# A change to a kernel

A Trainium2 kernel in Tile. Each change is traced through the code before it is run; then its result is given, and at the end why.

## The inputs

From the reference program:

~~~python
D_MODEL = 1024
BATCH = 1
SEQ = 256
DEPTH = 2
CHUNK = 64
Q_BLOCK = 128
EPS = 1e-6
ROPE_BASE = 10000.0
RET_HEADS = 4
RET_DK = 128
RET_DV = 256
RET_QK = RET_HEADS * RET_DK
RET_V = RET_HEADS * RET_DV
LRU_WIDTH = D_MODEL
LRU_BLOCKS = 8
LRU_BW = LRU_WIDTH // LRU_BLOCKS
CONV_W = 4
LRU_C = 8.0
FOX_HEADS = 8
FOX_DH = 128
FOX_W = FOX_HEADS * FOX_DH
D_FF = 4 * D_MODEL
N_BRANCH = 3
SPLITS = (RET_QK, RET_QK, RET_V, RET_V, LRU_WIDTH, LRU_WIDTH, FOX_W, FOX_W, FOX_W, FOX_HEADS, N_BRANCH * D_MODEL)
D_IN = 2 * RET_QK + 2 * RET_V + 2 * LRU_WIDTH + 3 * FOX_W + FOX_HEADS + N_BRANCH * D_MODEL
kernel_name = 'chunk_causal_hybrid_retention_rglru_fox_block'
_drawn_inputs = setup_inputs
def setup_inputs(seed: int = 0) -> dict:
    key = jax.random.key(seed)
    ks = jax.random.split(key, 28)
    f32 = jnp.float32
    L, D = DEPTH, D_MODEL
    def nrm(k, shape, scale):
        return jax.random.normal(k, shape, f32) * scale
    a0 = jax.random.uniform(ks[14], (L, LRU_WIDTH), f32, 0.9, 0.999)
    s = a0 ** (1.0 / LRU_C)
    lam = jnp.log(s) - jnp.log1p(-s)
    return {
        'x': nrm(ks[0], (BATCH, SEQ, D), 1.0),
        'c': nrm(ks[1], (BATCH, D), 1.0),
        'ada_w': nrm(ks[2], (L, D, 6 * D), D ** -0.5),
        'ada_b': nrm(ks[3], (L, 6 * D), 0.02),
        'norm_pre_mix': 1.0 + nrm(ks[4], (L, D), 0.05),
        'norm_post_mix': 1.0 + nrm(ks[5], (L, D), 0.05),
        'norm_pre_mlp': 1.0 + nrm(ks[6], (L, D), 0.05),
        'norm_post_mlp': 1.0 + nrm(ks[7], (L, D), 0.05),
        'w_in': nrm(ks[8], (L, D, D_IN), D ** -0.5),
        'conv_w': nrm(ks[9], (L, CONV_W, LRU_WIDTH), CONV_W ** -0.5),
        'conv_b': nrm(ks[10], (L, LRU_WIDTH), 0.02),
        'lru_w_a': nrm(ks[11], (L, LRU_BLOCKS, LRU_BW, LRU_BW), LRU_BW ** -0.5),
        'lru_b_a': nrm(ks[12], (L, LRU_WIDTH), 0.02),
        'lru_w_x': nrm(ks[13], (L, LRU_BLOCKS, LRU_BW, LRU_BW), LRU_BW ** -0.5),
        'lru_b_x': nrm(ks[15], (L, LRU_WIDTH), 0.02),
        'lru_lambda': lam,
        'fox_b_f': jax.random.uniform(ks[16], (L, FOX_HEADS), f32, 1.0, 5.0),
        'ret_w_o': nrm(ks[17], (L, RET_V, D), RET_V ** -0.5),
        'lru_w_o': nrm(ks[18], (L, LRU_WIDTH, D), LRU_WIDTH ** -0.5),
        'fox_w_o': nrm(ks[19], (L, FOX_W, D), FOX_W ** -0.5),
        'w_out': nrm(ks[20], (L, D, D), D ** -0.5),
        'mlp_w1': nrm(ks[21], (L, D, D_FF), D ** -0.5),
        'mlp_w2': nrm(ks[22], (L, D_FF, D), D_FF ** -0.5),
    }
def setup_inputs(seed=0):
    import zlib
    import numpy as np
    out = dict(_drawn_inputs(seed))
    spreads = {}
    factors = {'conv_b': 3.109, 'lru_b_a': 34.473, 'lru_b_x': 8.0}
    for name, (base, spread) in spreads.items():
        noise = np.random.default_rng([zlib.crc32(name.encode()), seed]).standard_normal(out[name].shape)
        drawn = base * np.exp(spread * noise) if base else spread * noise
        out[name] = jnp.asarray(drawn.astype(out[name].dtype))
    for name, factor in factors.items():
        out[name] = (out[name] * factor).astype(out[name].dtype)
    return out
~~~

## The kernel

This version passes the check below.

~~~python
import math
from contextlib import ExitStack
import numpy as np
import concourse.bass as bass
import concourse.tile as tile
from concourse import mybir
from concourse._compat import with_exitstack
F32 = mybir.dt.float32
F32R = mybir.dt.float32r
I32 = mybir.dt.int32
BF16 = mybir.dt.bfloat16
AF = mybir.ActivationFunctionType
ALU = mybir.AluOpType
PSUM = bass.MemoryType.PSUM
KH = 4
NRAW = 5
NHL = 4
PL = None
ROW_SLOTS = {('rv', 0): (PL, PL), ('qk', 0): (PL, PL), ('rv', 1): ('T1', 'T2'), ('qk', 1): ('T3', 'T4'),
             ('rv', 2): (PL, PL), ('qk', 2): (PL, PL), ('rv', 3): ('T8', 'T10'), ('qk', 3): ('T5', 'T9')}
SLOTS = {('lru', 0): ('T3', 'T4'),
         ('rv', 0): ('T2', PL), ('rv', 1): (PL, PL), ('rv', 2): (PL, 'T6'), ('rv', 3): ('T9', 'T10'),
         ('w_o', 0): ('T5', 'T6'), ('w_o', 3): ('T8', 'T9'),
         ('w1', 0): ('T10', PL), ('w1', 1): (PL, PL), ('w1', 2): (PL, 'T6'), ('w1', 3): ('T5', 'T8'),
         ('w2', 14): ('T6', 'T9'), ('w2', 15): ('T10', 'T1')}
TRN = 3
TRF = (0, 3)
PIN = True
DEEP = ('w1', 'w2', 'w_f')
SPARE_SLOTS = (PL, PL, PL, PL, 'T6', 'T9', 'T10')
P = 128
D = 1024
KD = D // P
S = 256
L = 2
FF = 4 * D
NH_R = 4
NH_F = 8
C = 256
EPS = 1e-6
QSCALE = 128 ** -0.5
GELU_C = math.sqrt(2.0 / math.pi)
PARTS = {'sh_m': 0, 'sc_m': 1, 'gt_m': 2, 'sh_f': 3, 'sc_f': 4, 'gt_f': 5}
W_IN = {'rq': (0, 512), 'rk': (512, 512), 'rv': (1024, 1024), 'rg': (2048, 1024), 'lx': (3072, 1024),
        'ly': (4096, 1024), 'fq': (5120, 1024), 'fk': (6144, 1024), 'fv': (7168, 1024),
        'g0': (8200, 1024), 'g1': (9224, 1024), 'g2': (10248, 1024)}
FF_OFF = 8192
VEC = {}
_o = 0
for _n, _w in (('ada_b', 48), ('pre_mix', 8), ('post_mix', 8), ('pre_mlp', 8), ('post_mlp', 8), ('conv_w', 32),
               ('conv_b', 8), ('b_a', 8), ('b_x', 8), ('lam', 8), ('b_f', 8)):
    VEC[_n] = (_o, _w)
    _o += _w
NVEC = _o
CON = {}
_o = 0
for _n, _w in (('ident', 128), ('cos', 256), ('sin', 256), ('dec', NH_R * 256), ('mask', 256), ('tri', 256)):
    CON[_n] = (_o, _w)
    _o += _w
NCON = _o
def mix_order(l):
    first = 'g0 g0 g0 lx g0 lx g1 lx g1 lx lru' if l == 0 else \
            'rv rv rv rv rq rk g0 rq rk g0 lx g0 lx g0 lx g1 lx lru g1'
    rest = 'rg rg rg rg g1 w_r w_r w_r w_r g1 ly ly ly ly fq w_l w_l w_l w_l fv fv fv fv fq fq fq fk fk fk fk g2 g2 g2 ' \
           'g2 w_f w_f w_f w_f w_o w_o w_o w_o'
    order = first.split() + rest.split()
    return [(n, order[:i].count(n)) for i, n in enumerate(order)]
def mlp_order():
    w1 = lambda g: [('w1', 4 * g + c) for c in range(4)]
    w2 = lambda g: [('w2', 4 * g + c) for c in range(4)]
    return w1(0) + w1(1) + w2(0) + w1(2) + w2(1) + w1(3) + w2(2) + w2(3)
def wide(name, cix):
    return name in ('rv', 'w_o', 'w2') or (name == 'w1' and cix < 4)
def weight_order():
    order = [o for c in range(4) for o in (('ada', 0, 'sc_m', c), ('ada', 0, 'sh_m', c), ('rows', 0, 'rv', c),
                                           ('rows', 0, 'qk', c))]
    def spread(l, gem, ada, lo, hi):
        at = [lo + (hi - lo) * i // max(len(ada), 1) for i in range(len(ada))]
        for i, (n, c) in enumerate(gem):
            order.append(('gemm', l, n, c))
            while at and at[0] <= i:
                at.pop(0)
                order.append(ada.pop(0))
        assert not ada
    for l in range(L):
        n = len(mix_order(l))
        spread(l, mix_order(l), [('ada', l, p, c) for p in ('gt_m', 'sc_f', 'sh_f') for c in range(4)], n - 25, n - 8)
        parts = [(l, 'gt_f')] + ([(l + 1, 'sc_m'), (l + 1, 'sh_m')] if l + 1 < L else [])
        spread(l, mlp_order(), [('ada',) + p + (c,) for p in parts for c in range(4)], 5, 25)
    return order
ORDER = weight_order()
@with_exitstack
def trunk_kernel(ctx, tc, x, c, vec, con, ffw, wts, out):
    nc = tc.nc
    cpool = ctx.enter_context(tc.tile_pool(name="cpool", bufs=1))
    wp = ctx.enter_context(tc.tile_pool(name="wp", bufs=2))
    up = ctx.enter_context(tc.tile_pool(name="up", bufs=1))
    tp = ctx.enter_context(tc.tile_pool(name="tp", bufs=2))
    sp = ctx.enter_context(tc.tile_pool(name="sp", bufs=2))
    pg = ctx.enter_context(tc.tile_pool(name="pg", bufs=2, space=PSUM))
    pa = ctx.enter_context(tc.tile_pool(name="pa", bufs=4, space=PSUM))
    dp = ctx.enter_context(tc.tile_pool(name="dp", bufs=2, space=bass.MemoryType.DRAM))
    pz = ctx.enter_context(tc.tile_pool(name="pz", bufs=2, space=PSUM))
    V, A, T = nc.vector, nc.scalar, nc.tensor
    csb = cpool.tile([P, NCON], F32, name="csb")
    vsb = cpool.tile([P, L, NVEC], F32, name="vsb")
    sir = cpool.tile([P, D], F32, name="sir")
    xs = cpool.tile([P, 2, D], F32, name="xs")
    ccol = sp.tile([P, KD], F32, name="ccol")
    nc.sync.dma_start(ccol, c)
    nc.sync.dma_start(csb[:, :P], con[:, :P])
    for t in range(2):
        nc.sync.dma_start(xs[:, t, :], x[t])
    nc.sync.dma_start(vsb, vec)
    def cn(name):
        o, w = CON[name]
        return csb[:, o:o + w]
    def vc(l, name):
        o, w = VEC[name]
        return vsb[:, l, o:o + w]
    ident = cn('ident')
    ones = cpool.tile([P, P], F32, name="ones")
    V.memset(ones, 1.0)
    col1 = cpool.tile([P, 1], F32, name="col1")
    V.memset(col1, 1.0)
    mhalf = cpool.tile([P, 8], F32, name="mhalf")
    V.memset(mhalf, -0.5)
    lf = cpool.tile([P, 2, P], F32, name="lf")
    V.memset(lf, 0.0)
    NPT = 2
    pth = [cpool.tile([P, 512], F32R, name=f"pth{i}") for i in range(NPT)]
    ptl = [cpool.tile([P, 512], F32R, name=f"ptl{i}") for i in range(NPT)]
    sel = cpool.tile([P, NH_F, P], F32R, name="sel")
    def log1p(e, n):
        d = sp.tile([P, 16], F32, name="lp_d", tag="lp_d")[:, :n]
        z = sp.tile([P, 16], F32, name="lp_z", tag="lp_z")[:, :n]
        w = sp.tile([P, 16], F32, name="lp_w", tag="lp_w")[:, :n]
        p = sp.tile([P, 16], F32, name="lp_p", tag="lp_p")[:, :n]
        V.tensor_scalar(d, e, 2.0, None, ALU.add)
        V.reciprocal(d, d)
        V.tensor_tensor(z, e, d, ALU.mult)
        V.tensor_tensor(w, z, z, ALU.mult)
        V.tensor_scalar(p, w, 1.0 / 15, None, ALU.mult)
        for k in (13, 11, 9, 7, 5, 3):
            V.scalar_tensor_tensor(p, p, 1.0 / k, w, ALU.add, ALU.mult)
        V.scalar_tensor_tensor(p, p, 1.0, z, ALU.add, ALU.mult)
        return p
    def rstd(total, n, scale, eng=nc.gpsimd):
        v = sp.tile([P, 8], F32, name="rs_v", tag="rs_v")[:, :n]
        r = sp.tile([P, 8], F32, name="rs_r", tag="rs_r", bufs=4)[:, :n]
        eng.tensor_scalar(v, total, scale, EPS, ALU.mult, ALU.add)
        nc.gpsimd.tensor_tensor(r, v, mhalf[:, :n], ALU.pow)
        return r
    def sumsq(ms, sq, first, last):
        nc.gpsimd.tensor_tensor(sq[:, 0, :], sq[:, 0, :], sq[:, 1, :], ALU.add)
        for j in range(2):
            T.matmul(ms[:, j:j + 1], sq[:, 0, j * P:(j + 1) * P], col1, start=(first and j == 0),
                     stop=(last and j == 1), skip_group_check=True)
    pos = [0]
    def raw_half(i, extra=None):
        n = C if extra is None else C + NH_F
        t = wp.tile([P, KH, n], F32, name="wraw", tag="wraw", bufs=NRAW)
        src = wts[pos[0], i]
        if extra is None:
            nc.sync.dma_start(t.rearrange("p k c -> p (k c)"), src)
        else:
            nc.sync.dma_start(t[:, :, :C], src.rearrange("p (k c) -> p k c", k=KH))
            nc.sync.dma_start(t[:, :, C:], extra[:, i * KH:(i + 1) * KH, :])
        return t
    spare = [0]
    def load_split(l, name, cix, rows=False, between=None):
        parts = []
        for i in range(2):
            t = raw_half(i, ffw[l] if (name, cix) == ('fv', 0) else None)
            n = t.shape[-1]
            if rows:
                own = ROW_SLOTS[name, cix][i]
            elif (name, cix) in SLOTS:
                own = SLOTS[name, cix][i]
            elif name in ('w1', 'w2') and (name, cix) < ('w2', 12):
                own = SPARE_SLOTS[spare[0] % len(SPARE_SLOTS)]
                spare[0] += 1
            else:
                own = PL
            if own:
                both = U(own, [P, 2, KH, C], F32R, "wown")
                hi, lo = both[:, 0], both[:, 1]
            else:
                hi = wp.tile([P, KH, n], F32R, name="whi", tag="whi", bufs=NHL)
                lo = wp.tile([P, KH, n], F32R, name="wlo", tag="wlo", bufs=NHL)
            A.copy(hi, t)
            if between and i == 0:
                between()
            V.tensor_tensor(lo, t, hi.bitcast(F32), ALU.subtract)
            parts.append((hi, lo))
        pos[0] += 1
        if rows:
            return [[p.rearrange("p (k j) c -> p k (j c)", k=2) for p in hl] for hl in parts]
        if wide(name, cix):
            parts = [[p.rearrange("p (k j) c -> p k (j c)", k=2) for p in hl] for hl in parts]
            return [(parts[k // 2][0][:, k % 2, :], parts[k // 2][1][:, k % 2, :]) for k in range(KH)]
        return [(parts[k // KH][0][:, k % KH, :], parts[k // KH][1][:, k % KH, :]) for k in range(KD)]
    mods = {l: cpool.tile([P, 48], F32, name=f"mod{l}") for l in range(L)}
    def silu_rows():
        th = sp.tile([P, KD], F32, name="cth")
        A.activation(th, ccol, AF.Tanh, scale=0.5)
        V.scalar_tensor_tensor(th, th, 1.0, ccol, ALU.add, ALU.mult)
        for j, copy in ((0, A.copy), (1, V.tensor_copy)):
            ps = pa.tile([P, 4, P], F32, name="crp", tag="a")
            for k in range(4):
                T.transpose(ps[:, k, :], th[:, 4 * j + k:4 * j + k + 1].to_broadcast([P, P]), ident)
            copy(sir[:, j * 512:(j + 1) * 512], ps.rearrange("p k c -> p (k c)"))
    def mod_bias(l, o, n, src):
        V.tensor_tensor(mods[l][:, o:o + n], src, vc(l, 'ada_b')[:, o:o + n], ALU.add)
    def ada_step(l, part, cix):
        m = sp.tile([P, 2], F32, name="mcol")
        for j in range(2):
            t = raw_half(j).rearrange("p k c -> p (k c)")
            V.scalar_tensor_tensor(t, t, 0.5, sir, ALU.mult, ALU.mult, accum_out=m[:, j:j + 1])
        pos[0] += 1
        mod_bias(l, PARTS[part] * 8 + 2 * cix, 2, m)
    ahead = []
    def prefetch(n=2):
        while len(ahead) < n and pos[0] < len(ORDER):
            o = ORDER[pos[0]]
            if o[0] == 'gemm':
                ahead.append((o[1:], load_split(*o[1:])))
            else:
                ada_step(*o[1:])
    def weight(l, name, cix):
        prefetch(3 if name in DEEP else 2)
        key, w = ahead.pop(0)
        assert key == (l, name, cix), (key, l, name, cix)
        return w
    sides = []
    BAR = object()
    class Side:
        def __init__(self, gen, *after):
            self.gen, self.after, self.done = gen, after, False
            sides.append(self)
        def step(self):
            if any(not a.done for a in self.after):
                return BAR
            c = next(self.gen, None)
            if c is None:
                self.done = True
                sides.remove(self)
                return 0.0
            return c
    def side(budget=None):
        if budget is None:
            while sides:
                sides[0].step()
            return
        i = 0
        while budget > 0 and i < len(sides):
            n, c = len(sides), sides[i].step()
            if c is BAR:
                i += 1
            elif len(sides) == n:
                budget -= c
    def finish(s):
        while not s.done:
            for x in sides[:sides.index(s) + 1]:
                x.step()
    def mod(l, part):
        return mods[l][:, PARTS[part] * 8:PARTS[part] * 8 + 8]
    def mm3(ps, ah, al, bh, bl, start, stop, **kw):
        T.matmul(ps, ah, bh, start=start, stop=False, **kw)
        T.matmul(ps, ah, bl, start=False, stop=False, **kw)
        T.matmul(ps, al, bh, start=False, stop=stop, **kw)
    def gemm(w, xh, xl, ps=None, start=True, stop=True):
        if ps is None:
            ps = pg.tile([P, 2, S], F32, name="ps", tag="g")
        for k in range(KD):
            for m in range(2):
                ms = slice(m * P, (m + 1) * P)
                mm3(ps[:, m, :], w[k][0][:, ms], w[k][1][:, ms], xh[:, k, :], xl[:, k, :],
                    start and k == 0 and m == 0, stop and k == KD - 1 and m == 1, skip_group_check=True)
        return ps
    def gemm_n(w, xh, xl, ps=None):
        if ps is None:
            ps = pg.tile([P, 2, C], F32, name="ps", tag="g")
        for k in range(KD):
            for t in range(2):
                tk = slice(t * P, (t + 1) * P)
                own = type(ps) is list
                mm3(ps[t] if own else ps[:, t, :], xh[:, k, tk], xl[:, k, tk], w[k][0], w[k][1],
                    k == 0 and (own or t == 0), k == KD - 1 and (own or t == 1), skip_group_check=True)
        return ps
    def gemm_wide(i, w, xh, xl, ps, t, start, stop):
        tk = slice(t * P, (t + 1) * P)
        for k in range(KH):
            kx = KH * (i // 2) + k
            mm3(ps, xh[:, kx, tk], xl[:, kx, tk], w[k][0], w[k][1], start and kx == 0, stop and kx == KD - 1)
    def quad_banks(*pools):
        return [[pool.tile([P, 512], F32, name="ps", tag=tag) for j in range(2)] for pool, tag in pools]
    def last_quad(ws, xh, xl, nm, banks, start):
        for t in range(2):
            for i in range(4):
                if (t, i) == (1, 3):
                    nm.transposes(0)
                gemm_wide(i, ws[i], xh, xl, banks[t][i % 2], t, start, True)
            for j in range(2):
                nm.chunk(banks[t][j], j, t)
            nm.finish(t)
    def first_quad(l, name, nm, evac):
        ws = [weight(l, name, i) for i in range(4)]
        banks = quad_banks((pg, "g"), (pa, "a"))
        for t in range(2):
            for i in range(4):
                if (t, i) == (0, 3):
                    nm.transposes(1)
                gemm_wide(i, ws[i], *nm.h, banks[t][i % 2], t, True, True)
            for j in range(2):
                evac(banks[t][j], t, j)
    def U(tag, shape, dt, name):
        return up.tile(shape, dt, name=name, tag=tag)
    def tmp(tag, name, dt=F32, shape=(P, 2, S), **kw):
        return tp.tile(list(shape), dt, name=name, tag=tag, **kw)
    def pre_scale(l, sub, a):
        V.scalar_tensor_tensor(a, mod(l, 'sc_' + sub), 1.0, vc(l, 'pre_mix' if sub == 'm' else 'pre_mlp'),
                               ALU.add, ALU.mult)
    def new_h():
        return (U("hh", [P, KD, S], F32R, "hh"), U("hl", [P, KD, S], F32R, "hl"))
    def square_sum(x, acc):
        j = tp.tile([P, D], BF16, name="junk", tag="t0")[:, :x.shape[-1]]
        A.activation(j, x, AF.Square, accum_out=acc)
    def transposed(x, k0, out, pin=False):
        pt = pz.tile([P, 4, P], F32, name="xT", tag="z")
        for k in range(4):
            i = T.transpose(pt[:, k, :], x[:, (k0 + k) * P:(k0 + k + 1) * P], ident)
            if pin and k == 0:
                tc.keep_in_program_order(i)
        out(pt, k0)
    def first_rows():
        silu_rows()
        xn = U("T6", [P, 2, D], F32, "xn")
        xr = U("T7", [P, KD, S], F32, "xr")
        def norm(t):
            ss = sp.tile([P, 1], F32, name="ss1")
            square_sum(xs[:, t, :], ss)
            r = rstd(ss, 1, 1.0 / D)
            V.tensor_scalar(xn[:, t, :], xs[:, t, :], r, None, ALU.mult)
            for k0 in (0, 4):
                transposed(xn[:, t, :], k0, lambda pt, k0: A.copy(xr[:, k0:k0 + 4, t * P:(t + 1) * P], pt))
        a = sp.tile([P, KD], F32, name="a0")
        hh, hl = new_h()
        for s in range(4):
            for t, part in enumerate(('sc_m', 'sh_m')):
                if s == 0:
                    norm(t)
                ada_step(0, part, s)
            ks = slice(2 * s, 2 * s + 2)
            sh = mod(0, 'sh_m')
            def rows():
                V.scalar_tensor_tensor(a[:, ks], mod(0, 'sc_m')[:, ks], 1.0, vc(0, 'pre_mix')[:, ks], ALU.add,
                                       ALU.mult)
                for k in (2 * s, 2 * s + 1):
                    f = tmp("t1", "hf")
                    A.activation(hh[:, k, :], xr[:, k, :], AF.Identity, bias=sh[:, k:k + 1], scale=a[:, k:k + 1])
                    V.tensor_scalar(f[:, 0, :], xr[:, k, :], a[:, k:k + 1], sh[:, k:k + 1], ALU.mult, ALU.add)
                    V.tensor_tensor(hl[:, k, :], f[:, 0, :], hh[:, k, :].bitcast(F32), ALU.subtract)
            w = load_split(0, 'rv', s, True, rows)
            if s == 0:
                rv = [[pool.tile([P, 2, C], F32, name="rvp", tag=tag) for pool, tag in ((pg, "g"), (pz, "z"))]
                      for t in range(2)]
                qk = [[pa.tile([P, 2, S], F32, name="qkp", tag="a") for i in range(2)] for j in range(2)]
            for j in range(2):
                for t in range(2):
                    tk = slice(t * P, (t + 1) * P)
                    for kk in range(2):
                        k = 2 * s + kk
                        mm3(rv[t][j].rearrange("p h c -> p (h c)"), hh[:, k, tk], hl[:, k, tk], w[j][0][:, kk, :],
                            w[j][1][:, kk, :], k == 0, k == KD - 1)
            w = load_split(0, 'qk', s, True)
            if s == 3:
                nc.sync.dma_start(csb[:, P:5 * P], con[:, P:5 * P])
                prefetch(1)
                nc.sync.dma_start(csb[:, 5 * P:], con[:, 5 * P:])
            for j in range(2):
                for i in range(2):
                    for kk in range(2):
                        k = 2 * s + kk
                        for m in range(2):
                            cs = slice((2 * i + m) * P, (2 * i + m + 1) * P)
                            mm3(qk[j][i][:, m, :], w[j][0][:, kk, cs], w[j][1][:, kk, cs], hh[:, k, :], hl[:, k, :],
                                k == 0 and m == 0, k == KD - 1 and m == 1, skip_group_check=True)
        return (hh, hl), rv, qk
    class Norms:
        def __init__(self, l, sub, nxt, tags):
            self.nxt = nxt
            n = 24 if nxt else 8
            cols = sp.tile([P, 24], F32, name="rcols")
            V.tensor_tensor(cols[:, 0:8], mod(l, 'gt_' + sub), vc(l, 'post_mix' if sub == 'm' else 'post_mlp'),
                            ALU.mult)
            if nxt:
                pre_scale(*nxt, cols[:, 8:16])
                V.tensor_copy(cols[:, 16:24], mod(nxt[0], 'sh_' + nxt[1]))
            pt = pz.tile([24, P], F32, name="rT", tag="z")
            T.transpose(pt[:n, :], cols[:, :n], ident)
            row = sp.tile([24, P], F32, name="rrow", bufs=1)
            A.copy(row[:n], pt[:n])
            d = dp.tile([24, P], F32, name="drow")
            nc.sync.dma_start(d[:n], row[:n])
            r1 = U(tags[0], [P, 2, D], F32, "rows1")
            self.g = r1[:, 0, :]
            def spread(dst, i):
                src = d[8 * i:8 * i + 8].rearrange("a b -> (a b)")[None, :].to_broadcast([P, D])
                nc.sync.dma_start(dst, src)
            spread(self.g, 0)
            if nxt:
                r2 = U(tags[1], [P, 2, D], F32, "rows2")
                self.a, self.sh = r1[:, 1, :], r2[:, 0, :]
                spread(self.a, 1)
                spread(self.sh, 2)
                self.tmp = r2[:, 1, :]
            self.y = U(tags[2], [P, 2, D], F32, "y")
            self.ss = sp.tile([P, 2, 2], F32, name="ss")
            self.h = None
        def chunk(self, ps, i, t):
            cs = slice(i * 2 * C, (i + 1) * 2 * C)
            square_sum(ps, self.ss[:, t, i:i + 1])
            if i == 1:
                s1 = sp.tile([P, 1], F32, name="s1")
                nc.gpsimd.tensor_tensor(s1, self.ss[:, t, 0:1], self.ss[:, t, 1:2], ALU.add)
                self.r = rstd(s1, 1, 1.0 / D)
            V.tensor_tensor(self.y[:, t, cs], ps, self.g[:, cs], ALU.mult)
        def finish(self, t):
            xt = xs[:, t, :]
            for cs in (slice(0, 512), slice(512, D)):
                V.scalar_tensor_tensor(xt[:, cs], self.y[:, t, cs], self.r, xt[:, cs], ALU.mult, ALU.add)
                if not self.nxt:
                    nc.sync.dma_start(out[t][:, cs], xt[:, cs])
            if not self.nxt:
                return
            if self.h is None:
                self.h = new_h()
            hh, hl = self.h
            s2 = sp.tile([P, 1], F32, name="s2")
            square_sum(xt, s2)
            V.tensor_tensor(self.tmp, xt, self.a, ALU.mult)
            r = rstd(s2, 1, 1.0 / D)
            for cs in (slice(0, 512), slice(512, D)):
                f = self.tmp[:, cs]
                V.scalar_tensor_tensor(f, f, r, self.sh[:, cs], ALU.mult, ALU.add)
        def transposes(self, t):
            if not self.nxt:
                return
            hh, hl = self.h
            tk = slice(t * P, (t + 1) * P)
            def put(pt, k0):
                ks = slice(k0, k0 + 4)
                A.copy(hh[:, ks, tk], pt)
                V.tensor_tensor(hl[:, ks, tk], pt, hh[:, ks, tk].bitcast(F32), ALU.subtract)
            for k0 in (0, 4):
                transposed(self.tmp, k0, put, PIN)
    sp2 = cpool.tile([P, L, 8], F32, name="sp2")
    sp4 = cpool.tile([P, L, 8], F32, name="sp4")
    hba = cpool.tile([P, L, 8], F32, name="hba")
    hbx = cpool.tile([P, L, 8], F32, name="hbx")
    def late_consts():
        pin = tc.keep_in_program_order
        for t in pth + ptl:
            pin(A.copy(t[:, 0:P], lf[:, 0, :]))
        for i in range(NH_F):
            pin(A.mul(sel[:, i, :], ident[:, i:i + 1].to_broadcast([P, P]), -1.0))
        lam = vsb[:, :, VEC['lam'][0]:VEC['lam'][0] + 8]
        e = sp.tile([P, L, 8], F32, name="lam_e")
        pin(A.activation(e, lam, AF.Abs))
        A.activation(e, e, AF.Exp, scale=-1.0)
        p = log1p(e.rearrange("p l k -> p (l k)"), 16).rearrange("p (l k) -> p l k", l=L)
        n = sp.tile([P, L, 8], F32, name="lam_n")
        pin(V.tensor_scalar(n, lam, -1.0, 0.0, ALU.mult, ALU.max))
        V.scalar_tensor_tensor(n, p, 2.0, n, ALU.mult, ALU.add)
        V.tensor_scalar(sp2, n, 2.0, None, ALU.mult)
        V.tensor_scalar(sp4, n, -4.0, None, ALU.mult)
        pin(V.tensor_scalar(hba, vsb[:, :, VEC['b_a'][0]:VEC['b_a'][0] + 8], 0.5, None, ALU.mult))
        pin(V.tensor_scalar(hbx, vsb[:, :, VEC['b_x'][0]:VEC['b_x'][0] + 8], 0.5, None, ALU.mult))
    ptc = [0]
    def next_pt():
        i = ptc[0] % NPT
        ptc[0] += 1
        return pth[i], ptl[i]
    LONG = ('lx', 'ly')
    BUDGET = {'lx': 0.6, 'rq': 0.8, 'rk': 0.8, 'rv': 1.6, 'g0': 3.0, 'rg': 1.4, 'w_r': 2.4, 'ly': 0.8, 'g1': 3.0,
              'w_l': 1.7, 'fq': 2.4, 'fv': 2.4, 'fk': 2.4, 'g2': 3.0, 'w_f': 1.2, 'w_o': 1.0}
    def mixer(l, nm, h=None, rvp=None, qkp=None):
        hh, hl = h or nm.h
        def G(name, i, x=None, natural=False):
            side(BUDGET[name])
            w = weight(l, name, i)
            ps = pa.tile([P, 2, S], F32, name="ps", tag="a") if name in LONG else None
            return (gemm_n if natural else gemm)(w, *(x or (hh, hl)), ps)
        def pair(i):
            return slice(2 * i, 2 * i + 2)
        def lo(out, x, hi):
            V.tensor_tensor(out, x, hi.bitcast(F32), ALU.subtract)
        u = U("T6", [P, KD, S], F32, "lru_u")
        ta = U("T7", [P, KD, S], F32, "lru_t")
        aa = U("T8", [P, KD, S], F32, "lru_a")
        wc = vc(l, 'conv_w').rearrange("p (i k) -> p i k", i=4)
        wl = []
        def lru_gates(i):
            ks = pair(i)
            uh = tmp("uh", "uh", F32R, bufs=1)
            ul = tmp("ul", "ul", F32R, bufs=1)
            A.copy(uh, u[:, ks, :])
            lo(ul, u[:, ks, :], uh)
            yield 0.6
            yield BAR
            pss = []
            for g in range(2):
                ps = pa.tile([P, 2, S], F32, name="lg", tag="a")
                pss.append(ps)
                for m in range(2):
                    k = 2 * i + m
                    cs = slice(g * P, (g + 1) * P)
                    mm3(ps[:, m, :], wl[0][k][0][:, cs], wl[0][k][1][:, cs], uh[:, m, :], ul[:, m, :], True, True)
            ti = tmp("t1", "ti")
            for m in range(2):
                k = 2 * i + m
                A.activation(aa[:, k, :], pss[0][:, m, :], AF.Tanh, bias=hba[:, l, k:k + 1], scale=0.5)
                A.activation(ti[:, m, :], pss[1][:, m, :], AF.Tanh, bias=hbx[:, l, k:k + 1], scale=0.5)
                A.activation(ta[:, k, :], aa[:, k, :], AF.Tanh, bias=sp2[:, l, k:k + 1], scale=sp2[:, l, k:k + 1])
                A.activation(aa[:, k, :], aa[:, k, :], AF.Exp, bias=sp4[:, l, k:k + 1], scale=sp4[:, l, k:k + 1])
            V.scalar_tensor_tensor(u[:, ks, :], ti, 1.0, u[:, ks, :], ALU.add, ALU.mult)
            yield 0.6
            V.scalar_tensor_tensor(aa[:, ks, :], aa[:, ks, :], 1.0, ta[:, ks, :], ALU.add, ALU.mult)
            yield 0.6
            V.tensor_scalar(aa[:, ks, :], aa[:, ks, :], -1.0, 1.0, ALU.mult, ALU.add)
            V.tensor_scalar(ta[:, ks, :], ta[:, ks, :], 0.0, None, ALU.max)
            yield 0.7
        def recurrence():
            tc.keep_in_program_order(A.activation(ta, ta, AF.Sqrt, scale=1.0 / 16))
            yield 0.0
            for i in range(4):
                ks = pair(i)
                V.scalar_tensor_tensor(ta[:, ks, :], aa[:, ks, :], 1.0, ta[:, ks, :], ALU.add, ALU.mult)
                yield 0.6
                V.tensor_tensor(u[:, ks, :], u[:, ks, :], ta[:, ks, :], ALU.mult)
                yield 0.6
                for m in (2 * i, 2 * i + 1):
                    V.tensor_tensor_scan(u[:, m, :], aa[:, m, :], u[:, m, :], 0.0, ALU.mult, ALU.add)
                    yield 0.6
        qk = {}
        vh = U("T3", [P, 2, D], F32R, "rvh")
        vl = U("T4", [P, 2, D], F32R, "rvl")
        dec = cn('dec').rearrange("p (h q) -> p h q", h=NH_R)
        ret = {}
        def ret_head(h):
            if h == 0:
                ret['o'] = U("T5", [P, NH_R, 2, S], F32, "ro_o")
                ret['ms'] = pz.tile([P, 2 * NH_R], F32, name="msr", tag="z")
            ps = pa.tile([P, 512], F32, name="rs", tag="a")
            for kb, off in ((1, 0), (0, S)):
                rq, rk = qk['rq'], qk['rk']
                mm3(ps[:, off:off + S], rk[:, 0, h, kb * P:(kb + 1) * P], rk[:, 1, h, kb * P:(kb + 1) * P],
                    rq[:, 0, h, :], rq[:, 1, h, :], True, True)
            pr = tmp("t2", "pr", shape=(P, 384))
            V.tensor_tensor(pr[:, 0:P], ps[:, P:S], dec[:, h, 0:P], ALU.mult)
            V.tensor_tensor(pr[:, P:384], ps[:, S:512], dec[:, h, :], ALU.mult)
            ph, pl = next_pt()
            A.copy(ph[:, P:512], pr)
            lo(pl[:, P:512], pr, ph[:, P:512])
            yield 1.1
            yield BAR
            po = pa.tile([P, 2, S], F32, name="ropv", tag="a")
            for d in range(2):
                cs = slice(h * 256 + d * P, h * 256 + (d + 1) * P)
                for kb, off in ((0, S), (1, 0)):
                    mm3(po[:, d, :], vh[:, kb, cs], vl[:, kb, cs], ph[:, off:off + S], pl[:, off:off + S], kb == 0,
                        kb == 1)
            sq = tmp("t0", "sq")
            A.activation(sq, po, AF.Square)
            A.copy(ret['o'][:, h], po)
            yield BAR
            sumsq(ret['ms'][:, 2 * h:2 * h + 2], sq, h == 0, h == NH_R - 1)
            yield 0.0
        def ret_norm():
            o = ret['o']
            rr = rstd(ret['ms'], 2 * NH_R, 1.0 / 256, V)
            V.tensor_scalar(rr, rr, 0.5, None, ALU.mult)
            yield BAR
            for g in range(2):
                R = pa.tile([P, 2, S], F32, name="Rr", tag="a")
                for i in range(4):
                    T.transpose(R[:, i // 2, (i % 2) * P:(i % 2 + 1) * P],
                                rr[:, 4 * g + i:4 * g + i + 1].to_broadcast([P, P]), ident)
                for m in range(2):
                    h = 2 * g + m
                    V.tensor_tensor(o[:, h], o[:, h], R[:, m, None, :].to_broadcast([P, 2, S]), ALU.mult)
                yield 1.2
        cum = []
        def forget(z):
            e = sp.tile([P, 2, NH_F], F32, name="ffe")
            V.tensor_tensor(z, z, vc(l, 'b_f')[:, None, :].to_broadcast([P, 2, NH_F]), ALU.add)
            A.activation(e, z, AF.Abs)
            A.activation(e, e, AF.Exp, scale=-1.0)
            yield 0.2
            yield BAR
            p1 = log1p(e.rearrange("p t h -> p (t h)"), 16).rearrange("p (t h) -> p t h", t=2)
            V.tensor_scalar(z, z, 0.0, None, ALU.min)
            V.scalar_tensor_tensor(lf[:, :, 0:NH_F], p1, -2.0, z, ALU.mult, ALU.add)
            yield 1.5
            for _ in range(4):
                yield BAR
            pc = pz.tile([P, S], F32, name="pc", tag="z")
            T.matmul(pc, lf[:, 0, :], cn('tri'), start=True, stop=False, skip_group_check=True)
            T.matmul(pc[:, P:], lf[:, 1, :], cn('tri')[:, :P], start=False, stop=True, skip_group_check=True)
            ch = tmp("ch", "ch", F32R, (P, S), bufs=1)
            cl = tmp("cl", "cl", F32R, (P, S), bufs=1)
            A.copy(ch, pc)
            lo(cl, pc, ch)
            cum.extend((ch, cl))
            yield 0.4
        def rv_evac(ps, h, t):
            mu = sp.tile([P, 2], F32, name="mu", bufs=4)
            V.tensor_reduce(mu, ps, mybir.AxisListType.X, ALU.add)
            V.tensor_scalar(mu, mu, -1.0 / 256, None, ALU.mult)
            for i in range(2):
                cs = slice(h[i] * C, (h[i] + 1) * C)
                A.activation(vh[:, t[i], cs], ps[:, i, :], AF.Identity, bias=mu[:, i:i + 1])
                V.scalar_tensor_tensor(vl[:, t[i], cs], ps[:, i, :], mu[:, i:i + 1], vh[:, t[i], cs].bitcast(F32),
                                       ALU.add, ALU.subtract)
        if rvp:
            for j in range(2):
                for t in range(2):
                    rv_evac(rvp[t][j], (2 * j, 2 * j + 1), (t, t))
        else:
            first_quad(l, 'rv', nm, lambda ps, t, j: rv_evac(ps.rearrange("p (h c) -> p h c", h=2), (2 * j, 2 * j + 1),
                                                             (t, t)))
        qk.update(rq=U("T1", [P, 2, NH_R, S], F32R, "rq"), rk=U("T2", [P, 2, NH_R, S], F32R, "rk"))
        heads = []
        def rope(name, i, ps):
            t = qk[name]
            sw = tmp("t1", "sw")
            A.copy(sw[0:64], ps[64:128])
            A.copy(sw[64:128], ps[0:64])
            r = tmp("t2", "ro")
            V.tensor_tensor(r, ps, cn('cos')[:, None, :].to_broadcast([P, 2, S]), ALU.mult)
            V.tensor_tensor(sw, sw, cn('sin')[:, None, :].to_broadcast([P, 2, S]), ALU.mult)
            yield 1.2
            V.tensor_tensor(r, r, sw, ALU.add)
            A.copy(t[:, 0, pair(i), :], r)
            lo(t[:, 1, pair(i), :], r, t[:, 0, pair(i), :])
            yield 1.2
        def add_heads(i, *after):
            heads.extend(Side(ret_head(h), *after, *heads[h - NPT:h - NPT + 1]) for h in (2 * i, 2 * i + 1))
            if i == 1:
                heads.append(Side(ret_norm(), *heads))
        gate = {}
        def gate_evac(b, i):
            if i == 0:
                gate[b] = U("T9" if b else "T10", [P, KD, S], F32, "gate")
            A.activation(gate[b][:, pair(i), :], G(f'g{b}', i), AF.Tanh, scale=0.5)
        def merge(b, wname, i, y):
            ps = G(wname, i, y)
            ks = pair(i)
            mg = gate[0][:, ks, :]
            if b == 0:
                V.scalar_tensor_tensor(mg, mg, 1.0, ps, ALU.add, ALU.mult)
                return
            t = tmp("t1", "mt")
            V.scalar_tensor_tensor(t, gate[b][:, ks, :], 1.0, ps, ALU.add, ALU.mult)
            V.tensor_tensor(mg, mg, t, ALU.add)
        def conv(i):
            ps = G('lx', i)
            for m in range(2):
                k = 2 * i + m
                A.activation(u[:, k, :], ps[:, m, :], AF.Identity, bias=vc(l, 'conv_b')[:, k:k + 1],
                             scale=wc[:, 3, k:k + 1])
            for s in (1, 2, 3):
                for m in range(2):
                    k = 2 * i + m
                    V.scalar_tensor_tensor(u[:, k, s:], ps[:, m, :S - s], wc[:, 3 - s, k:k + 1], u[:, k, s:],
                                           ALU.mult, ALU.add)
        def ret_gate(i, y):
            ps = G('rg', i)
            th = tmp("t1", "th")
            A.activation(th, ps, AF.Tanh, scale=0.5)
            V.scalar_tensor_tensor(th, th, 1.0, ps, ALU.add, ALU.mult)
            V.tensor_tensor(th, th, ret['o'][:, i], ALU.mult)
            A.copy(y[0][:, pair(i), :], th)
            lo(y[1][:, pair(i), :], th, y[0][:, pair(i), :])
        def gelu_gate(i, y):
            ps = G('ly', i)
            g = tmp("t1", "ge")
            A.activation(g, ps, AF.Square, scale=math.sqrt(0.044715))
            V.scalar_tensor_tensor(g, g, 1.0, ps, ALU.add, ALU.mult)
            A.activation(g, g, AF.Tanh, scale=GELU_C)
            V.scalar_tensor_tensor(g, g, 1.0, ps, ALU.add, ALU.mult)
            V.tensor_tensor(g, g, u[:, pair(i), :], ALU.mult)
            A.copy(y[0][:, pair(i), :], g)
            lo(y[1][:, pair(i), :], g, y[0][:, pair(i), :])
        def fox_q(i, qh, ql):
            ps = G('fq', i)
            A.mul(qh[:, pair(i), :], ps, QSCALE)
            V.scalar_tensor_tensor(ql[:, pair(i), :], ps, QSCALE, qh[:, pair(i), :].bitcast(F32), ALU.mult,
                                   ALU.subtract)
        def fox_v(i, vh, vl):
            cs = slice(i * C, (i + 1) * C)
            if i:
                ps = G('fv', i, natural=True)
                A.copy(vh[:, :, cs], ps)
                lo(vl[:, :, cs], ps, vh[:, :, cs])
                return
            side(BUDGET['fv'])
            pf = [pa.tile([P, C + NH_F], F32, name="pf", tag="a") for t in range(2)]
            gemm_n(weight(l, 'fv', 0), hh, hl, pf)
            z = sp.tile([P, 2, NH_F], F32, name="ffz")
            for t in range(2):
                A.copy(vh[:, t, cs], pf[t][:, :C])
                lo(vl[:, t, cs], pf[t][:, :C], vh[:, t, cs])
                V.tensor_copy(z[:, t, :], pf[t][:, C:])
            Side(forget(z))
        def fox_k(i, kh, kl):
            ps = G('fk', i)
            A.copy(kh[:, pair(i), :], ps)
            lo(kl[:, pair(i), :], ps, kh[:, pair(i), :])
            Side(fox(i))
        mk = cn('mask')
        def fox(i):
            ss, sms = [], []
            for m in range(2):
                h = 2 * i + m
                ps = pa.tile([P, 2, S], F32, name="fs", tag="a")
                for qb in range(2):
                    qs = slice(qb * P, (qb + 1) * P)
                    T.matmul(ps[:, qb, :], sel[:, h, :], cum[0], start=True, stop=False)
                    T.matmul(ps[:, qb, :], sel[:, h, :], cum[1], start=False, stop=False)
                    mm3(ps[:, qb, :], fq[0][:, h, qs], fq[1][:, h, qs], fk[0][:, h, :], fk[1][:, h, :], False, True)
                s = tmp("t2", "sm", shape=(P, 384))
                mx = sp.tile([P, 2], F32, name="mx")
                sm = sp.tile([P, 2], F32, name="sm_")
                ss.append(s)
                sms.append(sm)
                V.tensor_tensor_reduce(out=s[:, 0:P], in0=ps[:, 0, 0:P], in1=mk[:, P:S], scale=1.0, scalar=-3e38,
                                       op0=ALU.add, op1=ALU.max, accum_out=mx[:, 0:1])
                V.tensor_tensor_reduce(out=s[:, P:384], in0=ps[:, 1, :], in1=mk, scale=1.0, scalar=-3e38,
                                       op0=ALU.add, op1=ALU.max, accum_out=mx[:, 1:2])
                V.tensor_scalar(mx, mx, -1.0, None, ALU.mult)
                A.activation(s[:, 0:P], s[:, 0:P], AF.Exp, bias=mx[:, 0:1], accum_out=sm[:, 0:1])
                A.activation(s[:, P:384], s[:, P:384], AF.Exp, bias=mx[:, 1:2], accum_out=sm[:, 1:2])
                yield 0.7
            for s, sm in zip(ss, sms):
                V.reciprocal(sm, sm)
                V.tensor_scalar(s[:, 0:P], s[:, 0:P], sm[:, 0:1], None, ALU.mult)
                V.tensor_scalar(s[:, P:384], s[:, P:384], sm[:, 1:2], None, ALU.mult)
            yield 1.0
            yield BAR
            pts = []
            for s in ss:
                pt = pa.tile([P, 512], F32, name="ft", tag="a")
                T.transpose(pt[:, P:2 * P], s[:, 2 * P:3 * P], ident)
                T.transpose(pt[:, 2 * P:3 * P], s[:, 0:P], ident)
                T.transpose(pt[:, 3 * P:4 * P], s[:, P:2 * P], ident)
                ph, pl = next_pt()
                pts.append((ph, pl))
                A.copy(ph[:, P:512], pt[:, P:512])
                lo(pl[:, P:512], pt[:, P:512], ph[:, P:512])
                yield 0.5
            yield BAR
            po = pa.tile([P, 2, S], F32, name="fo", tag="a")
            for m in range(2):
                h = 2 * i + m
                ph, pl = pts[m]
                cs = slice(h * P, (h + 1) * P)
                for kb, off in ((0, S), (1, 0)):
                    mm3(po[:, m, :], fv[0][:, kb, cs], fv[1][:, kb, cs], ph[:, off:off + S], pl[:, off:off + S], kb == 0,
                        kb == 1)
            A.copy(yf[0][:, pair(i), :], po)
            lo(yf[1][:, pair(i), :], po, yf[0][:, pair(i), :])
            yield 0.6
        if qkp:
            for i in range(2):
                add_heads(i, *[Side(rope(n, i, qkp[j][i])) for j, n in enumerate(('rq', 'rk'))])
            late_consts()
        for n, i in mix_order(l):
            if n in ('rq', 'rk'):
                for _ in rope(n, i, G(n, i)):
                    pass
                if n == 'rk':
                    add_heads(i)
            elif n in ('g0', 'g1', 'g2'):
                gate_evac(int(n[1]), i)
            elif n == 'lx':
                conv(i)
            elif n == 'lru':
                for h in heads[:NH_R]:
                    finish(h)
                wl.append(weight(l, 'lru', 0))
                gs = [Side(lru_gates(j)) for j in range(4)]
            elif n == 'rg':
                if i == 0:
                    finish(heads[-1])
                    yr = U("T1", [P, KD, S], F32R, "yrh"), U("T2", [P, KD, S], F32R, "yrl")
                ret_gate(i, yr)
            elif n == 'w_r':
                if i == 0:
                    rec = Side(recurrence(), *gs)
                merge(0, 'w_r', i, yr)
            elif n == 'ly':
                if i == 0:
                    finish(rec)
                    yl = U("T3", [P, KD, S], F32R, "ylh"), U("T4", [P, KD, S], F32R, "yll")
                gelu_gate(i, yl)
            elif n == 'w_l':
                merge(1, 'w_l', i, yl)
            elif n == 'fq':
                if i == 0:
                    fq = U("T1", [P, NH_F, S], F32R, "fqh"), U("T2", [P, NH_F, S], F32R, "fql")
                fox_q(i, *fq)
            elif n == 'fv':
                if i == 0:
                    fv = U("T3", [P, 2, D], F32R, "fvh"), U("T4", [P, 2, D], F32R, "fvl")
                fox_v(i, *fv)
            elif n == 'fk':
                if i == 0:
                    fk = U("T5", [P, NH_F, S], F32R, "fkh"), U("T6", [P, NH_F, S], F32R, "fkl")
                    yf = U("T7", [P, KD, S], F32R, "yfh"), U("T8", [P, KD, S], F32R, "yfl")
                fox_k(i, *fk)
            elif n == 'w_f':
                if i == 0:
                    side()
                    mh, ml = U("T1", [P, KD, S], F32R, "mh"), U("T2", [P, KD, S], F32R, "ml")
                    nm = Norms(l, 'm', (l, 'f'), ("T3", "T4", "T7"))
                merge(2, 'w_f', i, yf)
                ks = pair(i)
                A.mul(mh[:, ks, :], gate[0][:, ks, :], 0.5)
                V.scalar_tensor_tensor(ml[:, ks, :], gate[0][:, ks, :], 0.5, mh[:, ks, :].bitcast(F32), ALU.mult,
                                       ALU.subtract)
        ws = [weight(l, 'w_o', i) for i in range(4)]
        last_quad(ws, mh, ml, nm, quad_banks((pa, "a"), (pa, "a")), True)
        return nm
    def mlp(l, nm):
        hh, hl = nm.h
        nxt = (l + 1, 'm') if l + 1 < L else None
        hid = {}
        def new_hid(g):
            ta, tb = (("T1", "T2"), ("T3", "T4"))[g % 2]
            hid[g] = (U(ta, [P, KD, S], F32R, "mih"), U(tb, [P, KD, S], F32R, "mil"))
        def keep(g, ks, tk, f):
            hi, lo = hid[g][0][:, ks, tk], hid[g][1][:, ks, tk]
            A.copy(hi, f)
            V.tensor_tensor(lo, f, hi.bitcast(F32), ALU.subtract)
        def act(ps):
            r = tmp("t1", "mr", shape=ps.shape)
            A.activation(r, ps, AF.Relu)
            f = tmp("t2", "mf", shape=ps.shape)
            V.tensor_tensor(f, r, r, ALU.mult)
            return f
        new_hid(0)
        def first_act(ps, t, j):
            f = act(ps)
            pt = pa.tile([P, 4, P], F32, name="hT", tag="a")
            for m in range(4):
                T.transpose(pt[:, m, :], f[:, m * P:(m + 1) * P], ident)
            keep(0, slice(4 * j, 4 * j + 4), slice(t * P, (t + 1) * P), pt)
        first_quad(l, 'w1', nm, first_act)
        banks = quad_banks((pa, "a"), (pa, "a"))
        for name, i in mlp_order()[4:28]:
            w = weight(l, name, i)
            g, cix = divmod(i, 4)
            if name == 'w1':
                if cix == 0:
                    new_hid(g)
                keep(g, slice(2 * cix, 2 * cix + 2), slice(0, S), act(gemm(w, hh, hl)))
                continue
            for t in range(2):
                gemm_wide(cix, w, *hid[g], banks[t][cix % 2], t, g == 0, False)
        nm = Norms(l, 'f', nxt, ("T7", "T8", "T5"))
        last_quad([weight(l, 'w2', 12 + i) for i in range(4)], *hid[3], nm, banks, False)
        return nm
    nm = None
    for l in range(L):
        nm = mlp(l, mixer(l, nm) if l else mixer(l, None, *first_rows()))
    assert pos[0] == len(ORDER)
def constants():
    f32 = np.float32
    inv = (f32(10000.0) ** (-np.arange(64, dtype=f32) / f32(64))).astype(f32)
    ang = (np.arange(S, dtype=f32)[None, :] * inv[:, None]).astype(f32)
    cs, sn = np.cos(ang.astype(np.float64)), np.sin(ang.astype(np.float64))
    con = np.zeros((P, NCON), np.float64)
    def put(name, a):
        o, w = CON[name]
        con[:, o:o + w] = a
    put('ident', np.eye(P))
    put('cos', np.concatenate([cs, cs]))
    put('sin', np.concatenate([-sn, sn]))
    k = np.arange(P)[:, None]
    q = np.arange(S)[None, :]
    dec = []
    for h in range(NH_R):
        g = 1.0 - 2.0 ** (-5.0 - h)
        d = np.where(k // 64 <= q // 64, g ** np.abs(q - k), 0.0) * QSCALE
        dec.append(d)
    put('dec', np.concatenate(dec, 1))
    put('mask', np.where(q - P <= k, 0.0, -1e30))
    put('tri', np.where(k <= q, 1.0, 0.0))
    return con.astype(f32)
def layout(inputs):
    a = {n: np.asarray(v) for n, v in inputs.items()}
    f32 = np.float32
    def cols(v):
        return v.reshape(-1, P).T
    x = np.ascontiguousarray(a['x'].reshape(2, P, D))
    c = np.ascontiguousarray(a['c'].reshape(KD, P).T)
    vec = np.zeros((P, L, NVEC), f32)
    names = {'ada_b': 'ada_b', 'pre_mix': 'norm_pre_mix', 'post_mix': 'norm_post_mix', 'pre_mlp': 'norm_pre_mlp',
             'post_mlp': 'norm_post_mlp', 'conv_w': 'conv_w', 'conv_b': 'conv_b', 'b_a': 'lru_b_a', 'b_x': 'lru_b_x',
             'lam': 'lru_lambda'}
    for l in range(L):
        for n, src in names.items():
            o, w = VEC[n]
            vec[:, l, o:o + w] = cols(a[src][l].reshape(-1))
        o, w = VEC['b_f']
        vec[:, l, o:o + w] = a['fox_b_f'][l][None, :]
    ffw = np.ascontiguousarray(a['w_in'][:, :, FF_OFF:FF_OFF + NH_F].reshape(L, KD, P, NH_F).transpose(0, 2, 1, 3))
    wts = np.empty((len(ORDER), 2, P, KH * C), f32)
    for i, o in enumerate(ORDER):
        l = o[1]
        if o[0] == 'rows':
            s = W_IN['rv' if o[2] == 'rv' else 'rq'][0]
            w = a['w_in'][l][o[3] * C:(o[3] + 1) * C, s:s + D]
            wts[i] = w.reshape(2, P, 2, 512).transpose(2, 1, 0, 3).reshape(2, P, KH * C)
            continue
        if o[0] == 'ada':
            s = PARTS[o[2]] * D + o[3] * C
            w = a['ada_w'][l][:, s:s + C]
            wts[i] = w.T.reshape(2, P, D)
            continue
        n, j = o[2], o[3]
        if n == 'lru':
            w = np.concatenate([a['lru_w_a'][l], a['lru_w_x'][l]], 2).reshape(D, C)
        elif n in W_IN:
            w = a['w_in'][l][:, W_IN[n][0]:W_IN[n][0] + W_IN[n][1]]
        elif n == 'w1':
            w = a['mlp_w1'][l]
        elif n == 'w2':
            w, j = a['mlp_w2'][l][j // 4 * D:(j // 4 + 1) * D], j % 4
        else:
            w = a[{'w_r': 'ret_w_o', 'w_l': 'lru_w_o', 'w_f': 'fox_w_o', 'w_o': 'w_out'}[n]][l]
        if wide(n, j):
            w = w[j // 2 * 512:(j // 2 + 1) * 512, j % 2 * 512:(j % 2 + 1) * 512]
            wts[i] = w.reshape(2, 2, P, 512).transpose(0, 2, 1, 3).reshape(2, P, KH * C)
        else:
            w = w if n == 'lru' else w[:, j * C:(j + 1) * C]
            wts[i] = w.reshape(2, KH, P, C).transpose(0, 2, 1, 3).reshape(2, P, KH * C)
    return {'x': x, 'c': c, 'vec': vec, 'con': constants(), 'ffw': ffw, 'wts': wts}
def kernel(**inputs):
    import concourse.bacc as bacc
    from concourse.bass_utils import run_bass_kernel_spmd
    nc = bacc.Bacc("TRN2", target_bir_lowering=False, num_devices=1)
    arrays, args = {}, []
    for name, a in layout(inputs).items():
        arrays[f"in_{name}_dram"] = a
        args.append(nc.dram_tensor(f"in_{name}_dram", a.shape, mybir.dt.from_np(a.dtype), kind="ExternalInput").ap())
    args.append(nc.dram_tensor("out_0_dram", (2, P, D), F32, kind="ExternalOutput").ap())
    with tile.TileContext(nc) as tc:
        trunk_kernel(tc, *args)
    r = run_bass_kernel_spmd(nc, [arrays], core_ids=[0])
    o = r.results[0]["out_0_dram"]
    return np.asarray(o).reshape(1, S, D)
~~~

## The check

Each version is built for the chip and then run in the instruction-level simulator with its race detector on. The run must end, and the outputs must be finite and agree with the reference within bounds. A version can fail by a data race, a semaphore race, a deadlock, NaN or inf, wrong values, a read of memory that it has not written, or a refusal by the build. The simulator fills memory that was never written with NaN and refuses most reads of bytes that still belong to an earlier tile. Tile gives a tile its slot at its first write; tiles of one tag take their slots in the order in which the code first writes them, while other ready work may be reordered; a deadlock over slots is found when the kernel is built.

## Change 1, to the kernel above

~~~diff
--- before.py
+++ after.py
@@ -84,7 +84,7 @@
         assert not ada
     for l in range(L):
         n = len(mix_order(l))
-        spread(l, mix_order(l), [('ada', l, p, c) for p in ('gt_m', 'sc_f', 'sh_f') for c in range(4)], n - 25, n - 8)
+        spread(l, mix_order(l), [('ada', l, p, c) for p in ('gt_m', 'sc_f', 'sh_f') for c in range(4)], n - 23, n - 6)
         parts = [(l, 'gt_f')] + ([(l + 1, 'sc_m'), (l + 1, 'sh_m')] if l + 1 < L else [])
         spread(l, mlp_order(), [('ada',) + p + (c,) for p in parts for c in range(4)], 5, 25)
     return order
~~~

### Trace

1. The single hunk, in `weight_order`, changes the mixer's `spread` window from `n - 25, n - 8` to `n - 23, n - 6`. It moves the twelve `ada` entries (`gt_m`, `sc_f`, `sh_f`, four each) within `ORDER`. What follows is the place of each `ada_step`, so the time at which `mods[l]` columns are written, and the sequence of `wraw` tiles (tag `wraw`, 5 slots). No shape, tag, bank or semaphore is altered.

2. Does the host layout still match the kernel? `layout` walks `enumerate(ORDER)` to fill `wts[i]`, and the kernel reads `wts[pos[0], i]` from the same `ORDER`. The data follows the permutation. That closes the layout question.

3. Positions by hand. `rest` holds rg×4, g1, w_r×4, g1, ly×4, fq, w_l×4, fv×4, fq×3, fk×4, g2×4, w_f×4, w_o×4, which is 42 entries. For layer 0 `first` has 11, so n = 53; for layer 1 it has 19, so n = 61. Counting from the end, w_o 0 is n-4, w_f 0 is n-8, g2 3 is n-9, g2 0 is n-12.

4. The new `at` list is n-23 + 17·i//12, giving offsets 0, 1, 2, 4, 5, 7, 8, 9, 11, 12, 14, 15. The targets are `gt_m` at n-23, n-22, n-21, n-19; `sc_f` at n-18, n-16, n-15, n-14; `sh_f` at n-12, n-11, n-9, n-8. The old last target was n-25+15 = n-10. `order.append((‘gemm’, ...))` comes before the `while`, so the last entry, `('ada', l, 'sh_f', 3)`, stands directly after gemm w_f 0. All twelve are placed, so `assert not ada` holds.

5. Who reads `sh_f`, and when? In the mixer at `n == 'w_f'`, `i == 0`, the code runs `side()`, allocates `mh, ml`, then `nm = Norms(l, 'm', (l, 'f'), ...)`, and only afterwards `merge(2, 'w_f', i, yf)`, which reaches `weight`. `Norms.__init__` executes `V.tensor_copy(cols[:, 16:24], mod(nxt[0], 'sh_' + nxt[1]))`, reading all eight columns 24..31 of `mods[l]`.

6. Could the lookahead run `ada_step` for `sh_f` 3 before that? `prefetch(n)` loops only `while len(ahead) < n`. Take layer 0. At `weight(0,'g2',2)` the queue is [g2 2, g2 3], popped to [g2 3]. At `weight(0,'g2',3)`, `prefetch(2)` finds one entry; `ORDER[pos[0]]` is `ada sh_f 2` (target n-9, after g2 3), which is run, then gemm w_f 0 is loaded. The length is now 2 and the loop stops. After the pop `ahead` is [w_f 0] and `pos[0]` points at `ada sh_f 3`.

7. Does the deeper lookahead help? `prefetch(3 if name in DEEP else 2)` uses 3 for `w_f`, but that call happens inside `weight(l,'w_f',0)`, from `merge`, after `Norms` has been traced. The `side()` drain runs the generators still in `sides`, none of which calls `weight` or `prefetch`. Nothing else advances `pos[0]`.

8. The write concerned is `mod_bias(l, PARTS[part] * 8 + 2 * cix, 2, m)` with 3·8+6 = 30, so columns 30 and 31 of `mods[0]`. That tile comes from `cpool.tile([P, 48], F32, name=f"mod{l}")`, with no memset. Before `Norms`, layer 0 has written `sc_m`, `sh_m`, `gt_m`, `sc_f` and columns 24..29. Columns 30 and 31 have no earlier writer.

9. Could the scheduler move the later write ahead of the read? In traced order the read precedes the write, so the dependency is write-after-read and keeps the read first. The missing value is therefore certain on every schedule, and no race arises.

10. Where does it go? The bad columns would pass through `T.transpose(pt[:n, :], cols[:, :n], ident)`, then through `rrow`, `drow`, `self.sh` and the hidden rows. The earlier parts `gt_m` (last n-19) and `sc_f` (last n-14) are complete before `Norms`.

11. The `wraw` ring: each `raw_half` tile is consumed by the code directly after its load, `A.copy` with the subtract or the `scalar_tensor_tensor`, in the same traced order as its allocation. The moved entries create no held slot and no cycle.

12. Weighing: layout, ring and assertion close. The one fault is certain: `Norms` in layer 0 reads `mods[0][:, 30:32]` before `ada_step(0,'sh_f',3)` writes them. The first event expected is a read of memory never written, with NaN as its consequence further on, so G ranks above E.

Verdict before the run: it reads memory that it has not written, or goes out of bounds (chance of passing: 3 in 100).

### Result

The version read memory that it had not written, or went out of bounds.

~~~text
RuntimeError: Attempt to read data for sbuf tensor mod0_104 (id: 20) accessed memory that's partially uninitialized
~~~

## Trying a fix

Step 12 already names this fault: `mod0_104` is the tile of `mods[0]`, and its partly uninitialized bytes are columns 30 and 31. The repair tried puts `sh_f` 3 before gemm w_f 0 in `ORDER`; ending the window at `n - 7` does so and keeps the later start.

~~~diff
--- before.py
+++ after.py
@@ -85,5 +85,5 @@
     for l in range(L):
         n = len(mix_order(l))
-        spread(l, mix_order(l), [('ada', l, p, c) for p in ('gt_m', 'sc_f', 'sh_f') for c in range(4)], n - 23, n - 6)
+        spread(l, mix_order(l), [('ada', l, p, c) for p in ('gt_m', 'sc_f', 'sh_f') for c in range(4)], n - 23, n - 7)
         parts = [(l, 'gt_f')] + ([(l + 1, 'sc_m'), (l + 1, 'sh_m')] if l + 1 < L else [])
         spread(l, mlp_order(), [('ada',) + p + (c,) for p in parts for c in range(4)], 5, 25)
~~~

The last offset becomes 16·11//12 = 14, so `sh_f` 3 stands at n-9, after g2 3. The `prefetch(2)` of `weight(l, 'g2', 3)` holds one entry, runs that `ada_step`, then loads w_f 0, all before `Norms`. An `ada` entry adds nothing to `ahead`, so every gemm weight keeps its load point and slots. The remaining risk is an ordering effect of the denser `wraw` sequence, which looks small. Chance of passing: 95 in 100.

The patched version passed the check.

The run confirms that the read of unwritten memory is gone and that no further fault shows in the simulator; the patched version was not run on a chip. The patch cures the fault. It gives up part of the shift: four of the twelve `ada` entries, `sh_f` 3 among them, now stand one gemm later than in the original instead of two. A `prefetch(3)` traced before `Norms` is another place to mend, not tried.

## Why change 1 failed

The rule is that memory is written before it is read, and no memset covers this tile. The missing order comes from the code and the refusal from the message. In the original the last `sh_f` entry stood at n-10, after g2 2, so the lookahead reached it before `Norms` was traced.

A chip would be harmed too (not run): by the code, two of the eight shift columns would hold whatever SBUF contained, and they feed `self.sh`.

The trace in hindsight. The forecast of the failure was right. Steps 4 to 8 decided it, and they hold on a recount. The result settles which kind of event is met first, an unwritten read before any NaN. Step 10's account of how bad columns pass through the transpose remains not run, since the simulator stopped first. The patched version passed with only the end of the window changed, which bears out the position of the last entry as the deciding point. No step rested on left-out lines.

To carry over. When a change moves entries in an order that a lookahead queue consumes, compute the new position of the last producer and how far the queue has advanced when its consumer is traced, above all where the consumer is traced before the next queue call.
